# A change to a kernel

A Trainium2 kernel in Tile for eight cores. Each change is traced through the code before it is run; then its result is given, and at the end why.

## The inputs

From the reference program:

~~~python
D_MODEL = 1024
BATCH = 1
SEQ = 512
DEPTH = 1
GLA_HEADS = 4
GLA_DK = 128
GLA_DV = 256
GLA_GATE_RANK = 16
GLA_TAU = 16.0
GLA_CHUNK = 64
NSA_HEADS = 8
NSA_GROUPS = 2
NSA_REP = NSA_HEADS // NSA_GROUPS
NSA_DH = 64
NSA_CMP_LEN = 32
NSA_CMP_STRIDE = 16
NSA_SLC_LEN = 64
NSA_N_SEL = 16
NSA_WINDOW = 512
NSA_Q_BLOCK = 128
D_FF = 2816
RMS_EPS = 1e-6
NEG = -1e30
GLA_QK_W = GLA_HEADS * GLA_DK
GLA_V_W = GLA_HEADS * GLA_DV
NSA_Q_W = NSA_HEADS * NSA_DH
NSA_KV_W = NSA_GROUPS * NSA_DH
NSA_GATE_W = NSA_HEADS * 3
IN_SPLITS = (GLA_QK_W, GLA_QK_W, GLA_V_W, GLA_V_W, GLA_GATE_RANK,
             NSA_Q_W, NSA_KV_W, NSA_KV_W, NSA_KV_W, NSA_KV_W, NSA_KV_W, NSA_KV_W,
             NSA_GATE_W, D_MODEL, D_MODEL)
IN_WIDTH = 4 * GLA_QK_W // 2 + 2 * GLA_V_W + GLA_GATE_RANK + NSA_Q_W + 6 * NSA_KV_W + NSA_GATE_W + 2 * D_MODEL
kernel_name = 'gla_nsa_hybrid_block'
_drawn_inputs = setup_float32
def setup_float32(seed: int = 0) -> dict:
    key = jax.random.key(0)
    ks = jax.random.split(key, 24)
    f32 = jnp.float32
    def normal(k, shape, fan_in):
        return jax.random.normal(k, shape, f32) * (fan_in ** -0.5)
    def gain(k, shape):
        return 1.0 + 0.1 * jax.random.normal(k, shape, f32)
    Ld = DEPTH
    return {
        'x': jax.random.normal(ks[0], (BATCH, SEQ, D_MODEL), f32),
        'norm_mix_pre': gain(ks[1], (Ld, D_MODEL)),
        'norm_mix_post': gain(ks[2], (Ld, D_MODEL)),
        'norm_ffn_pre': gain(ks[3], (Ld, D_MODEL)),
        'norm_ffn_post': gain(ks[4], (Ld, D_MODEL)),
        'w_in': normal(ks[5], (Ld, D_MODEL, IN_WIDTH), D_MODEL),
        'gla_w_alpha2': normal(ks[6], (Ld, GLA_GATE_RANK, GLA_QK_W), GLA_GATE_RANK),
        'gla_b_alpha': 0.1 * jax.random.normal(ks[7], (Ld, GLA_QK_W), f32),
        'gla_norm_g': gain(ks[8], (Ld, GLA_DV)),
        'nsa_cmp_pe_k': 0.1 * jax.random.normal(ks[9], (Ld, NSA_CMP_LEN, NSA_DH), f32),
        'nsa_cmp_w1_k': normal(ks[10], (Ld, NSA_CMP_LEN * NSA_DH, NSA_DH), NSA_CMP_LEN * NSA_DH),
        'nsa_cmp_w2_k': normal(ks[11], (Ld, NSA_DH, NSA_DH), NSA_DH),
        'nsa_cmp_pe_v': 0.1 * jax.random.normal(ks[12], (Ld, NSA_CMP_LEN, NSA_DH), f32),
        'nsa_cmp_w1_v': normal(ks[13], (Ld, NSA_CMP_LEN * NSA_DH, NSA_DH), NSA_CMP_LEN * NSA_DH),
        'nsa_cmp_w2_v': normal(ks[14], (Ld, NSA_DH, NSA_DH), NSA_DH),
        'w_proj_gla': normal(ks[15], (Ld, GLA_V_W, D_MODEL), GLA_V_W),
        'w_proj_nsa': normal(ks[16], (Ld, NSA_Q_W, D_MODEL), NSA_Q_W),
        'w_out': normal(ks[17], (Ld, D_MODEL, D_MODEL), D_MODEL),
        'w_ffn_gate': normal(ks[18], (Ld, D_MODEL, D_FF), D_MODEL),
        'w_ffn_up': normal(ks[19], (Ld, D_MODEL, D_FF), D_MODEL),
        'w_ffn_down': normal(ks[20], (Ld, D_FF, D_MODEL), D_FF),
    }
def setup_float32(seed=0):
    import zlib
    import numpy as np
    out = dict(_drawn_inputs(seed))
    spreads = {}
    factors = {'nsa_cmp_pe_k': 8.0}
    for name, (base, spread) in spreads.items():
        noise = np.random.default_rng([zlib.crc32(name.encode()), seed]).standard_normal(out[name].shape)
        drawn = base * np.exp(spread * noise) if base else spread * noise
        out[name] = jnp.asarray(drawn.astype(out[name].dtype))
    for name, factor in factors.items():
        out[name] = (out[name] * factor).astype(out[name].dtype)
    return out
def setup_inputs():
    return {k: jnp.asarray(v).astype(jnp.bfloat16) for k, v in setup_float32(0).items()}
~~~

## The kernel

This version passes the check below.

~~~python
import ml_dtypes
import numpy as np
from concourse import mybir
import concourse.bass as bass
from concourse.masks import make_identity
AX = ("core_a", "core_b", "hbm")
BF = mybir.dt.bfloat16
F32 = mybir.dt.float32
ACTF = mybir.ActivationFunctionType
ALU = mybir.AluOpType
GROUPS = [list(range(8))]
def input_shard_spec():
    col = (None, None, AX)
    return {
        "x": (None, AX, None),
        "w_ffn_gate": col,
        "w_ffn_up": col,
        "w_proj_gla": col,
        "w_proj_nsa": col,
        "nsa_cmp_w1_k": (None, AX, None),
        "nsa_cmp_w1_v": (None, AX, None),
    }
def kernel(tc, ins, outs):
    nc = tc.nc
    x = ins["x"][0]
    w_in = ins["w_in"][0].rearrange("(k p) c -> p k c", p=128)
    pos = np.arange(512)
    endc = np.minimum(16 * np.arange(32) + 31, 511)
    rows = np.zeros((8, 3, 544), np.float32)
    for c in range(8):
        s = 2.0 ** -(c + 1)
        rows[c, 0, :] = 1.0
        rows[c, 1, :512] = s * 64 * (pos // 64)
        rows[c, 2, :512] = s * (pos % 64)
        rows[c, 1, 512:] = s * 64 * (endc // 64)
        rows[c, 2, 512:] = s * (endc % 64)
    rows_t = nc.inline_tensor(rows.astype(ml_dtypes.bfloat16), name="own_alibi_rows")
    q_idx = np.arange(128)[:, None]
    masks = np.zeros((128, 3, 128), np.float32)
    masks[:, 0, :] = np.where(np.arange(128)[None, :] <= q_idx, 0.0, -1e30)
    masks[:, 1, :] = np.where(q_idx <= np.arange(128)[None, :], 0.0, -1e30)
    for i in range(4):
        t = i * 128 + np.arange(128)[:, None]
        n = np.arange(32)[None, :]
        ok = (16 * n + 31 <= t) & (n < 31)
        masks[:, 2, i * 32:(i + 1) * 32] = np.where(ok, 0.0, -1e30)
    masks_t = nc.inline_tensor(masks.astype(ml_dtypes.bfloat16), name="own_masks")
    s_idx = np.arange(128)[:, None]
    c_idx = np.arange(128)[None, :]
    blk = ((s_idx // 64 == c_idx // 64) & (s_idx <= c_idx)).astype(np.float32)
    gmask_t = nc.inline_tensor(blk.astype(np.int16), name="own_gmask")
    pair = (np.arange(128)[:, None] % 64 == np.arange(128)[None, :] % 64).astype(np.float32)
    pair_t = nc.inline_tensor(pair, name="own_pair")
    row2 = (np.arange(128)[:, None] // 2 == np.arange(64)[None, :]).astype(np.float32)
    row2_t = nc.inline_tensor(row2, name="own_row2")
    import contextlib
    ENG = mybir.EngineType
    with contextlib.ExitStack() as st:
        P = st.enter_context(tc.sbuf_pool(name="p", bufs=1))
        PS = st.enter_context(tc.psum_pool(name="ps", bufs=8))
        def ps(shape, dtype=F32, name="bank"):
            return PS.tile(shape, dtype, name=name, tag="bank")
        TF = st.enter_context(tc.sbuf_pool(name="tf", bufs=8))
        E8 = st.enter_context(tc.sbuf_pool(name="e8", bufs=3))
        TB = st.enter_context(tc.sbuf_pool(name="tbp", bufs=4))
        W16 = st.enter_context(tc.sbuf_pool(name="w16", bufs=4))
        SM = st.enter_context(tc.sbuf_pool(name="smp", bufs=7))
        def sb(shape, dtype, name):
            return P.tile(shape, dtype, name=name)
        def tf(shape, dtype, name):
            return TF.tile(shape, dtype, name=name, tag="tf")
        def tb(shape, dtype, name):
            return TB.tile(shape, dtype, name=name, tag="tb")
        def e8(shape, dtype, name):
            return E8.tile(shape, dtype, name=name, tag="e8")
        def w16(shape, dtype, name):
            return W16.tile(shape, dtype, name=name, tag="w16")
        st.enter_context(tc.manual_schedule(engines={ENG.PE, ENG.DVE, ENG.Activation, ENG.SP, ENG.Pool}))
        DEP = mybir.DependencyInfo(mybir.DependencyClass.Sync, mybir.DependencyReason.DATA)
        issued = []
        def load(out, in_, depth=3, after=None):
            d = nc.sync.dma_start(out=out, in_=in_)
            if len(issued) >= depth:
                tc.add_manual_dep(d.ins, issued[-depth].ins.name, DEP, reason="bounded load queue")
            if after is not None:
                tc.add_manual_dep(d.ins, after.ins.name, DEP, reason="load behind an exchange")
            issued.append(d)
            return d
        def exchange(dst, src, **kw):
            with tc.collective(replica_groups=GROUPS, shared_outs=[dst], sems=1) as cc:
                (r,) = cc.sems
                inc = cc.remote_dma_broadcast_einops(dst, src, remote_sem=r, **kw)
                cc.wait_inc(r, inc, acquire=[dst])
        rbs = w16([128, 1320 + 8 * 468 + 1024 + 512], BF, "rbs")
        hTq = rbs[:, 5064:6088].rearrange("p (k t) -> p k t", k=8)
        x2 = rbs[:, 6088:6600]
        rb = rbs[:, 0:1320]
        sna = rbs[:, 1320:1320 + 8 * 84].rearrange("p (s c) -> p s c", s=8)
        snk = rbs[:, 1320 + 8 * 84:5064].rearrange("p (s c) -> p s c", s=8)
        colrows = sb([18, 128], BF, "colrows")
        w1s = sb([128, 4, 64], BF, "w1s")
        xo = sb([128, 512], BF, "xo")
        nc.sync.dma_start(out=x2, in_=x.rearrange("t (h c) -> (t h) c", h=2))
        nc.scalar.dma_start(out=colrows[0:8], in_=ins["norm_mix_pre"][0].rearrange("(k p) -> k p", p=128))
        nc.scalar.preload_act_table_set("natural_log_exp_and_others")
        pid = nc.sync.partition_id()
        head = pid // 2
        vpid = nc.vector.partition_id()
        vhead = vpid // 2
        vgrp4 = (vpid // 4) * 4
        vquart = vpid % 4
        nc.sync.dma_start(out=rb, in_=w_in[:, bass.ds(pid, 1), 3072:4392].rearrange("p o c -> p (o c)"))
        wk = sb([128, 8, 128], BF, "wk")
        load(wk[:], w_in[:, :, bass.ds(512 + head * 128, 128)])
        wq = sb([128, 8, 128], BF, "wq")
        wr = sb([128, 8, 128], BF, "wr")
        wtok = sb([128, 8, 132], BF, "wtok")
        wmg = sb([128, 8, 2, 128], BF, "wmg")
        ident = sb([128, 128], BF, "ident")
        make_identity(nc, ident[:])
        pairm = sb([128, 128], F32, "pairm")
        row2s = sb([128, 64], F32, "row2s")
        nc.gpsimd.dma_start(out=row2s[:], in_=row2_t[:])
        epsc = sb([128, 1], F32, "epsc")
        nc.gpsimd.memset(epsc[:], 1e-6)
        onesf = sb([128, 128], F32, "onesf")
        nc.gpsimd.memset(onesf[:], 1.0)
        nc.gpsimd.memset(sna[:, :, 83:84], 0.0)
        ones = sb([128, 1], BF, "ones")
        nc.gpsimd.memset(ones[:], 1.0)
        nc.sync.dma_start(out=colrows[8:16], in_=ins["norm_ffn_pre"][0].rearrange("(k p) -> k p", p=128))
        nc.sync.dma_start(out=colrows[16:17], in_=ins["gla_norm_g"][0:1, bass.ds((pid % 2) * 128, 128)])
        nc.sync.dma_start(out=colrows[17:18], in_=ins["gla_b_alpha"][0:1, bass.ds(head * 128, 128)])
        wal2 = sb([80, 128], BF, "wal2")
        nc.sync.dma_start(out=wal2[64:80], in_=ins["gla_w_alpha2"][0][:, bass.ds(head * 128, 128)])
        pes = sb([32, 128], BF, "pes")
        nc.sync.dma_start(out=pes[:, 0:64], in_=ins["nsa_cmp_pe_k"][0])
        nc.sync.dma_start(out=pes[:, 64:128], in_=ins["nsa_cmp_pe_v"][0])
        nc.sync.dma_start(out=w1s[0:64], in_=ins["nsa_cmp_w1_k"][0].rearrange("(l d) e -> d l e", d=64))
        nc.sync.dma_start(out=w1s[64:128], in_=ins["nsa_cmp_w1_v"][0].rearrange("(l d) e -> d l e", d=64))
        kaug = [sb([67, 512], BF, f"kaug{b}") for b in range(2)]
        kca = sb([67, 32], BF, "kca")
        arow = rows_t[bass.ds(pid, 1)].rearrange("o r n -> (o r) n")
        for b in range(2):
            nc.sync.dma_start(out=kaug[b][64:67, :], in_=arow[:, 0:512])
        nc.sync.dma_start(out=kca[64:67, :], in_=arow[:, 512:544])
        msk = sb([128, 3, 128], BF, "msk")
        nc.sync.dma_start(out=msk[:], in_=masks_t[:])
        gmask = sb([128, 128], mybir.dt.int16, "gmask")
        nc.sync.dma_start(out=gmask[:], in_=gmask_t[:])
        w2bd = sb([128, 64], BF, "w2bd")
        nc.sync.dma_start(out=w2bd[0:64], in_=ins["nsa_cmp_w2_k"][0])
        nc.sync.dma_start(out=w2bd[64:128], in_=ins["nsa_cmp_w2_v"][0])
        hT = e8([128, 4, 2, 8, 64], BF, "hT")
        snk4 = snk.rearrange("p (g r) c -> p g r c", g=2)
        kvv = rb[:, 528:1296].rearrange("p (s g d) -> p s g d", s=6, g=2)
        wra = sb([128, 8, 84], BF, "wra")
        wrk = sb([128, 8, 384], BF, "wrk")
        w1all = sb([128, 8, 256], BF, "w1all")
        kvall = sb([128, 8, 384], BF, "kvall")
        kvm = sb([128, 384], BF, "kvm")
        w1v = w1all[:].rearrange("p r (l e) -> p (r l) e", l=4)
        first = st.enter_context(contextlib.ExitStack())
        cc0 = first.enter_context(tc.collective(replica_groups=GROUPS, shared_outs=[*[hT[:, j] for j in range(4)], wra[:], wrk[:], w1all[:], kvall[:]], sems=8))
        def send(cc, i, dst, src, **kw):
            inc = cc.remote_dma_broadcast_einops(dst, src, remote_sem=cc.sems[i], **kw)
            cc.wait_inc(cc.sems[i], inc, acquire=[dst])
        idle = sb([128, 512], BF, "idle")
        nc.vector.memset(idle[:].bitcast(mybir.dt.int32), 0)
        def warm(n, cols_=512):
            wb = ps([128, 512], F32, "warm")
            for _ in range(n):
                nc.tensor.matmul(wb[:, 0:cols_], lhsT=idle[:, 0:128], rhs=idle[:, 0:cols_], start=True, stop=True)
        KO = (0, 4, 1, 5, 2, 6, 3, 7)
        cols = sb([128, 18], F32, "cols")
        ss0 = sb([128, 1], F32, "ss0")
        warm(2)
        cps = ps([128, 8], BF, "cps")
        tps = []
        for q in range(2):
            tp = ps([128, 2, 128], BF, "tp")
            for jj in range(2):
                j = 2 * q + jj
                nc.tensor.transpose(tp[:, jj], x2[:, 128 * j:128 * j + 128], ident[:])
            tps.append(tp)
        nc.tensor.transpose(cps[:], colrows[0:8], ident[0:8, 0:8])
        junk0 = tf([128, 512], BF, "junk0")
        nc.scalar.activation(out=junk0[:], in_=x2, func=ACTF.Square, accum_out=ss0[:])
        nc.vector.tensor_copy(out=cols[:, 0:8], in_=cps[:])
        dss = sb([128, 64], F32, "dss")
        nc.vector.tensor_scalar(out=dss[:], in0=row2s[:], scalar1=ss0[:], scalar2=None, op0=ALU.mult)
        prow = ps([128, 64], F32, "prow")
        nc.tensor.matmul(prow[:], lhsT=onesf[:], rhs=dss[:], start=True, stop=True)
        warm(7)
        rrow = sb([128, 64], F32, "rrow")
        nc.scalar.activation(out=rrow[:], in_=prow[:], func=ACTF.Ln, scale=1.0 / 1024, bias=epsc[:])
        nc.scalar.activation(out=rrow[:], in_=rrow[:], func=ACTF.Exp, scale=-0.5)
        g1 = cols[:, 0:8].rearrange("p (h j) -> p j h", h=2)
        hraw = tf([128, 2, 4, 64], F32, "hraw")
        for q in range(2):
            nc.vector.tensor_tensor(out=hraw[:, q].rearrange("p (j h) t -> p j h t", h=2), in0=tps[q][:].rearrange("p j (t h) -> p j h t", h=2), in1=g1[:, 2 * q:2 * q + 2].unsqueeze(3).to_broadcast([128, 2, 2, 64]), op=ALU.mult)
        hmine = sb([128, 2, 4, 64], BF, "hmine")
        for q in range(2):
            nc.vector.tensor_tensor(out=hmine[:, q], in0=hraw[:, q], in1=rrow[:].unsqueeze(1).to_broadcast([128, 4, 64]), op=ALU.mult)
            for jj in range(2):
                send(cc0, 2 * q + jj, hT[:, 2 * q + jj], hmine[:, q, 2 * jj:2 * jj + 2], repeat="R p k t -> S p k R t")
        def hk(n):
            return hT[:, n // 2, n % 2].rearrange("p r t -> p (r t)")
        nc.vector.tensor_copy(out=sna[:, :, 0:64], in_=rb[:, 16:528].rearrange("p (s c) -> p s c", s=8))
        nc.vector.tensor_copy(out=sna[:, :, 64:80], in_=rb[:, 0:16].unsqueeze(1).to_broadcast([128, 8, 16]))
        nc.vector.tensor_copy(out=sna[:, :, 80:83], in_=rb[:, 1296:1320].rearrange("p (s c) -> p s c", s=8))
        send(cc0, 4, wra[:], sna, rearrange="R p S c -> S p R c")
        for n, s in enumerate((2, 4, 0, 1, 3, 5)):
            packed = nc.vector.tensor_copy(out=snk4[:, :, :, 64 * n:64 * n + 64], in_=kvv[:, s].unsqueeze(2).to_broadcast([128, 2, 4, 64]))
        send(cc0, 5, wrk[:], snk, rearrange="R p S c -> S p R c")
        load(wq[:], w_in[:, :, bass.ds(head * 128, 128)], after=packed)
        load(wr[:], w_in[:, :, bass.ds(2048 + pid * 128, 128)])
        load(wtok[:, :, 0:128], w_in[:, :, bass.ds(1024 + pid * 128, 128)])
        kvc = sb([128, 528], BF, "kvc")
        kvc0 = sb([128, 512], BF, "kvc0")
        q1 = sb([67, 512], BF, "q1")
        q2 = [sb([67, 512], BF, f"q2{b}") for b in range(2)]
        nc.gpsimd.memset(q1[64:67], 1.0)
        nc.gpsimd.memset(q1[64:65], 0.0)
        for b in range(2):
            nc.gpsimd.memset(q2[b][64:67], 1.0)
        nc.gpsimd.memset(kca[0:64], 0.0)
        rstm = sb([128, 8, 64], BF, "rstm")
        nc.gpsimd.memset(rstm[:], 1.0)
        nc.gpsimd.memset(rstm[:, :, 0:1], 0.0)
        vaug = sb([128, 4, 2, 65], BF, "vaug")
        nc.gpsimd.memset(vaug[:, :, :, 64:65], 1.0)
        attn = sb([128, 512], BF, "attn")
        nc.gpsimd.memset(attn[:].bitcast(mybir.dt.int32), 0)
        vcbd = sb([128, 4, 65], BF, "vcbd")
        nc.gpsimd.memset(vcbd[:], 0.0)
        for i in range(4):
            nc.gpsimd.memset(vcbd[32 * i:32 * i + 32, i, 64:65], 1.0)
        hs = sb([128, 32], BF, "hs")
        nc.gpsimd.memset(hs[:], 0.0)
        def projT(w, m, name, out=None, ks=range(8)):
            out = ps([m, 512], F32, name) if out is None else out
            for n in ks:
                nc.tensor.matmul(out[:], lhsT=w(KO[n]), rhs=hk(n), start=(n == 0), stop=(n == 7))
            return out
        nm = [sb([128, 4], BF, f"nm{b}") for b in range(2)]
        def maxrow(b):
            pm = ps([128, 512], F32, "pm")
            for i in range(4):
                nc.tensor.matmul(pm[64:65, 128 * i:128 * i + 128], lhsT=nm[b][:, i:i + 1], rhs=ident[:], start=True, stop=True)
            nc.scalar.copy(out=q2[b][64:65, :], in_=pm[64:65, :])
        v_sb = sb([128, 4, 128], BF, "v_sb")
        ge = sb([128, 4, 3], F32, "ge")
        def ptok(i):
            tok = slice(128 * i, 128 * i + 128)
            pt = ps([128, 131], F32, "pt")
            for n in range(8):
                nc.tensor.matmul(pt[:], lhsT=hk(n)[:, tok], rhs=wtok[:, KO[n], 0:131], start=(n == 0), stop=(n == 7))
            nc.vector.tensor_copy(out=v_sb[:, i], in_=pt[:, 0:128])
            nc.scalar.activation(out=ge[:, i], in_=pt[:, 128:131], func=ACTF.Exp, scale=-1.0)
        def pass2(b):
            pts = []
            ta, tb_, tc_ = [ps([128, 512], F32, "s2") for _ in range(3)]
            s2s = [ta[:, 0:512], tb_[:, 0:384], tc_[:, 0:256], tb_[:, 384:512]]
            for j in (0, 1, 3, 2):
                n = 512 - 128 * j
                nc.tensor.matmul(s2s[j], lhsT=kaug[b][:, 128 * j:128 * j + 128], rhs=q2[b][:, 128 * j:512], start=True, stop=False, skip_group_check=True)
                nc.tensor.matmul(s2s[j][:, 0:128], lhsT=ident[:], rhs=msk[:, 1, :], start=False, stop=True, skip_group_check=True)
            for j in range(4):
                pj = sb([128, 512 - 128 * j], BF, f"P{b}{j}")
                nc.scalar.activation(out=pj[:], in_=s2s[j], func=ACTF.Exp)
                pts.append(pj)
            return pts
        O = [None] * 3
        wgt = sb([128, 3, 4], F32, "wgt")
        osum = [sb([128, 4, 64], F32, f"osum{b}") for b in range(3)]
        obf = sb([128, 4, 64], BF, "obf")
        def pv(b, pts):
            O[1 + b] = ps([128, 4, 65], F32, f"O{1 + b}")
            for i in range(4):
                for j in range(i + 1):
                    nc.tensor.matmul(O[1 + b][:, i], lhsT=pts[j][:, 128 * (i - j):128 * (i - j) + 128], rhs=vaug[:, j, b], start=(j == 0), stop=(j == i))
        def weigh(*bs):
            ls = {b: sb([128, 4], F32, f"l{b}") for b in bs}
            for b in bs:
                nc.vector.tensor_scalar(out=ls[b][:], in0=O[b][:, :, 64], scalar1=1e-30, scalar2=None, op0=ALU.max)
            for b in bs:
                nc.vector.scalar_tensor_tensor(out=ls[b][:], in0=ge[:, :, b], scalar=1.0, in1=ls[b][:], op0=ALU.add, op1=ALU.mult)
            for b in bs:
                nc.vector.reciprocal(out=wgt[:, b], in_=ls[b][:])
            for b in bs:
                nc.vector.tensor_mul(out=osum[b][:], in0=O[b][:, :, 0:64], in1=wgt[:, b].unsqueeze(2).to_broadcast([128, 4, 64]))
        def sigm(out, src, name):
            e = tf([128, 512], F32, name + "_e")
            nc.scalar.activation(out=e[:], in_=src, func=ACTF.Exp, scale=-1.0)
            nc.scalar.activation(out=e[:], in_=e[:], func=ACTF.Ln, bias=1.0)
            nc.scalar.activation(out=out, in_=e[:], func=ACTF.Exp, scale=-1.0)
        SHIFT = 1.0 / 16
        kvg = kvall[:, bass.ds(vgrp4, 4), :]
        t = {}
        def mm8(out, lhs, rhs):
            for n in range(8):
                nc.tensor.matmul(out, lhsT=lhs(KO[n], n), rhs=rhs(KO[n], n), start=(n == 0), stop=(n == 7))
        def act(out, in_, func, **kw):
            nc.scalar.activation(out=out, in_=in_, func=func, **kw)
        pk = projT(lambda k: wk[:, k], 128, "pk")
        cps2 = ps([128, 18], BF, "cps2")
        nc.tensor.transpose(cps2[:], colrows[:], ident[0:18, 0:18])
        ppe = ps([128, 32], BF, "ppe")
        nc.tensor.transpose(ppe[:], pes[:], ident[0:32, 0:32])
        nc.vector.tensor_copy(out=hTq, in_=hT[:].rearrange("p j h r t -> p (j h) (r t)")[:, :, bass.ds(vquart * 128, 128)])
        nc.vector.tensor_copy(out=cols[:, 8:18], in_=cps2[:, 8:18])
        nc.vector.tensor_copy(out=kvc[:, 512:528], in_=ppe[:, 16:32])
        nc.vector.tensor_copy(out=kvc0[:, 496:512], in_=ppe[:, 0:16])
        pnq = projT(lambda k: wra[:, k, 0:80], 80, "pnq")
        aT = tb([80, 512], BF, "aT")
        nc.vector.tensor_copy(out=aT[64:80], in_=pnq[64:80])
        pkq = ps([128, 3, 128], F32, "pkq")
        mm8(pkq[:, 0], lambda k, n: wrk[:, k, 0:128], lambda k, n: hTq[:, n])
        pz = ps([128, 512], F32, "pz")
        nc.tensor.matmul(pz[:], lhsT=wal2[64:80], rhs=aT[64:80], start=True, stop=True)
        mm8(pkq[:, 1], lambda k, n: wrk[:, k, 128:256], lambda k, n: hTq[:, n])
        mm8(pkq[:, 2], lambda k, n: hTq[:, n], lambda k, n: wrk[:, k, 256:384])
        zabs = tf([128, 512], F32, "zabs")
        act(zabs[:], pz[:], ACTF.Abs, bias=cols[:, 17:18])
        zmin = tf([128, 512], F32, "zmin")
        nc.vector.tensor_scalar(out=zmin[:], in0=pz[:], scalar1=cols[:, 17:18], scalar2=0.0, op0=ALU.add, op1=ALU.min)
        ze = tf([128, 512], F32, "ze")
        act(ze[:], zabs[:], ACTF.Exp, scale=-1.0)
        kvdone = nc.vector.tensor_copy(out=kvm[:], in_=pkq[:].rearrange("p a b -> p (a b)"))
        send(cc0, 7, kvall[:], kvm[:], repeat="R p c -> S p R c")
        send(cc0, 6, w1all[:], w1s[:].rearrange("p l e -> p (l e)"), repeat="R p c -> S p R c")
        first.close()
        zl = tf([128, 512], F32, "zl")
        act(zl[:], ze[:], ACTF.Ln, bias=1.0)
        nc.scalar.mul(out=q1[0:64], in_=pnq[0:64], mul=0.125)
        nc.gpsimd.tensor_copy(out=wtok[:, :, 128:131], in_=wra[:, :, 80:83])
        for b in range(2):
            nc.gpsimd.tensor_copy(out=q2[b][0:64], in_=q1[0:64])
        for hf in range(2):
            nc.gpsimd.dma_start(out=xo[64 * hf:64 * hf + 64, :], in_=x[:, 512 * hf:512 * hf + 512])
        nc.gpsimd.dma_start(out=pairm[:], in_=pair_t[:])
        la = tf([128, 512], F32, "la")
        ladone = nc.vector.tensor_sub(out=la[:], in0=zmin[:], in1=zl[:])
        for j, base in enumerate((4392, 5416)):
            load(wmg[:, :, j, :], w_in[:, :, bass.ds(base + pid * 128, 128)], after=ladone)
        wpg = sb([128, 8, 128], BF, "wpg")
        load(wpg[:], ins["w_proj_gla"][0].rearrange("(k p) c -> p k c", p=128))
        wpn = sb([128, 8, 128], BF, "wpn")
        for hf in range(2):
            load(wpn[64 * hf:64 * hf + 64], ins["w_proj_nsa"][0].rearrange("(k p) c -> p k c", p=64))
        wo = w16([128, 8, 1024], BF, "wo")
        def load_wo(lo, hi, after=None):
            for i in range(lo, hi):
                load(wo[:, i], ins["w_out"][0].rearrange("(k p) c -> p k c", p=128)[:, i], after=after if i == lo else None)
        load_wo(0, 2)
        gpm = sb([128, 512], BF, "gpm")
        gpf = sb([128, 512], BF, "gpf")
        wfg = sb([128, 8, 384], BF, "wfg")
        wfu = sb([128, 8, 352], BF, "wfu")
        FT = ((0, 128), (128, 128), (256, 96))
        wd = [w16([128, 8, 1024], BF, f"wd{j}") for j in range(3)]
        wdv = ins["w_ffn_down"][0].rearrange("(r f) c -> f r c", f=352)
        def load_down(j, after=None, rs=range(8)):
            f0, fn = FT[j]
            for i in rs:
                load(wd[j][0:fn, i], wdv[f0:f0 + fn, i], depth=3, after=after if i == rs[0] else None)
        bcum = tf([128, 512], F32, "bcum")
        nc.vector.tensor_tensor_scan(out=bcum[:], data0=rstm[:].rearrange("p a b -> p (a b)"), data1=la[:], initial=0.0, op0=ALU.mult, op1=ALU.add)
        eb = sb([128, 512], F32, "eb")
        enb = tf([128, 512], F32, "enb")
        act(enb[:], bcum[:], ACTF.Exp, scale=-SHIFT)
        act(eb[:], bcum[:], ACTF.Exp, scale=SHIFT)
        pq = projT(lambda k: wq[:, k], 128, "pq")
        ke = sb([128, 512], BF, "ke")
        nc.vector.tensor_mul(out=ke[:], in0=pk[:], in1=enb[:])
        qe = sb([128, 512], BF, "qe")
        nc.vector.scalar_tensor_tensor(out=qe[:], in0=pq[:], scalar=128.0 ** -0.5, in1=eb[:], op0=ALU.mult, op1=ALU.mult)
        for t_, nm_ in ((gpm, "norm_mix_post"), (gpf, "norm_ffn_post")):
            for hf in range(2):
                nc.gpsimd.dma_start(out=t_[64 * hf:64 * hf + 64, :], in_=ins[nm_][0:1, 512 * hf:512 * hf + 512].to_broadcast([64, 512]))
        def group_keys():
            for b in range(2):
                nc.vector.tensor_copy(out=kaug[b][0:64].rearrange("p (r t) -> p r t", r=4), in_=kvall[64 * b:64 * b + 64, bass.ds(vgrp4, 4), 0:128])
        def group_cmp():
            group_values()
            nc.vector.tensor_copy(out=kvc[:, 0:512].rearrange("p (r t) -> p r t", r=4), in_=kvg[:, :, 128:256])
            nc.vector.tensor_copy(out=kvc0[:, 0:496], in_=kvc[:, 0:496])
        def group_values():
            nc.vector.tensor_copy(out=vaug[:, :, :, 0:64], in_=kvg[:, :, 256:384].rearrange("p r (b d) -> p r b d", b=2))
        def s1mm(b, mid=None):
            ta, tb_, tc_ = [ps([128, 512], F32, "s1") for _ in range(3)]
            t["s1", b] = [ta[:, 384:512], tb_[:, 0:256], ta[:, 0:384], tc_[:, 0:512]]
            for i in (2, 0, 1, 3):
                n = 128 * (i + 1)
                if i == 3 and mid:
                    mid()
                s1 = t["s1", b][i]
                nc.tensor.matmul(s1, lhsT=q1[:, 128 * i:128 * i + 128], rhs=kaug[b][:, 0:n], start=True, stop=False, skip_group_check=True)
                nc.tensor.matmul(s1[:, n - 128:n], lhsT=ident[:], rhs=msk[:, 0, :], start=False, stop=True, skip_group_check=True)
        def s1max(b, i):
            nc.vector.tensor_reduce(out=nm[b][:, i:i + 1], in_=t["s1", b][i], axis=mybir.AxisListType.X, op=ALU.max, negate=True)
        Tn = [SM.tile([128, 128], F32, name=f"T{n}", tag="T") for n in range(7)]
        Sb = [sb([128, 128], BF, f"S{n}") for n in range(7)]
        dcol = lambda m: eb[:, 64 * m + 63:64 * m + 64]
        def updates():
            t["pu"] = [ps([128, 4, 128], F32, "pu") for _ in range(2)]
            for n in range(7):
                b0 = 64 * (n % 2)
                nc.tensor.matmul(t["pu"][n % 2][:, n // 2], lhsT=keT[b0:b0 + 64, n // 2], rhs=v_sb[b0:b0 + 64, n // 2], start=True, stop=True)
        def chain(n):
            pu = t["pu"][n % 2][:, n // 2]
            if n == 0:
                nc.vector.tensor_copy(out=Tn[0][:], in_=pu)
            else:
                nc.vector.scalar_tensor_tensor(out=Tn[n][:], in0=Tn[n - 1][:], scalar=dcol(n - 1), in1=pu, op0=ALU.mult, op1=ALU.add)
            act(Sb[n][:], Tn[n][:], ACTF.Copy, scale=dcol(n))
        uall = e8([128, 8, 512], BF, "uall")
        onall = e8([128, 8, 256], BF, "onall")
        ssa = sb([128, 8, 4], F32, "ssa")
        mixr = sb([128, 8, 64], BF, "mixr")
        second = st.enter_context(contextlib.ExitStack())
        cc1 = second.enter_context(tc.collective(replica_groups=GROUPS, shared_outs=[ssa[:], uall[:], onall[:], mixr[:]], sems=4))
        pr = projT(lambda k: wr[:, k], 128, "pr")
        group_keys()
        sre = tf([128, 512], F32, "sre")
        sr = tf([128, 512], F32, "sr")
        prc = tf([128, 512], F32, "prc")
        act(sre[:], pr[:], ACTF.Exp, scale=-1.0)
        nc.scalar.copy(out=prc[:], in_=pr[:])
        ptok(0)
        ptok(1)
        group_cmp()
        pke = ps([128, 4, 128], BF, "pke")
        for i in range(4):
            nc.tensor.transpose(pke[:, i], ke[:, 128 * i:128 * i + 128], ident[:])
        keT = sb([128, 4, 128], BF, "keT")
        nc.scalar.copy(out=keT[:], in_=pke[:])
        ptok(2)
        ptok(3)
        act(sre[:], sre[:], ACTF.Ln, bias=1.0)
        act(sr[:], sre[:], ACTF.Exp, scale=-1.0)
        nc.gpsimd.tensor_mul(out=sr[:], in0=sr[:], in1=prc[:])
        pat = ps([128, 512], F32, "pat")
        for i in range(4):
            sl = slice(128 * i, 128 * i + 128)
            nc.tensor.matmul(pat[:, sl], lhsT=ke[:, sl], rhs=qe[:, sl], start=True, stop=True)
        nc.vector.copy_predicated(attn[:].rearrange("p (a b) -> p a b", a=4), gmask[:].unsqueeze(1).to_broadcast([128, 4, 128]), pat[:].rearrange("p (a b) -> p a b", a=4))
        updates()
        s1mm(0)
        for n in range(7):
            chain(n)
        ph = ps([128, 32], F32, "ph")
        for l in range(32):
            for a in (0, 64):
                src = kvc0[a:a + 64, l:l + 497] if l < 16 else kvc[a:a + 64, l:l + 497]
                nc.tensor.matmul(ph[a:a + 64, :], lhsT=w1v[a:a + 64, l], rhs=src.rearrange("p (o n) -> p o n", o=1)[:, 0, ::16], start=(l == 0), stop=(l == 31))
        gsg = sb([128, 2, 512], BF, "gsg")
        pm_ = projT(lambda k: wmg[:, k, 0], 128, "pmg")
        hb = sb([128, 1], F32, "hb")
        nc.vector.tensor_copy(out=hb[:], in_=ph[:, 31:32])
        h1 = sb([128, 31], F32, "h1")
        nc.vector.tensor_scalar(out=h1[:], in0=ph[:, 0:31], scalar1=hb[:], scalar2=None, op0=ALU.add)
        he = sb([128, 31], F32, "he")
        act(he[:], h1[:], ACTF.Exp, scale=-1.0)
        act(he[:], he[:], ACTF.Ln, bias=1.0)
        act(he[:], he[:], ACTF.Exp, scale=-1.0)
        mg0 = tf([128, 512], F32, "mg0")
        act(mg0[:], pm_[:], ACTF.Exp, scale=-1.0)
        s1max(0, 2)
        s1max(0, 0)
        nc.vector.tensor_mul(out=hs[:, 0:31], in0=h1[:], in1=he[:])
        s1max(0, 1)
        s1max(0, 3)
        po = ps([128, 512], F32, "po")
        for i in range(4):
            sl = slice(128 * i, 128 * i + 128)
            nc.tensor.matmul(po[:, sl], lhsT=v_sb[:, i], rhs=attn[:, sl], start=(i == 0), stop=False, skip_group_check=True)
        for n in range(1, 8):
            cs = slice(64 * n, 64 * n + 64)
            nc.tensor.matmul(po[:, cs], lhsT=Sb[n - 1][:], rhs=qe[:, cs], start=False, stop=(n == 7), skip_group_check=True)
        osq = tb([128, 512], BF, "osq")
        act(osq[:], po[:], ACTF.Square)
        maxrow(0)
        ssm = sb([128, 4], F32, "ssm")
        def mid():
            t["pss"] = ps([128, 192], F32, "pss")
            for i in range(4):
                nc.tensor.matmul(t["pss"][:, i:i + 1], lhsT=osq[:, 128 * i:128 * i + 128], rhs=ones[:], start=True, stop=True)
        s1mm(1, mid)
        pss = t["pss"]
        s1max(1, 2)
        s1max(1, 0)
        ssmdone = nc.vector.tensor_copy(out=ssm[:], in_=pss[:, 0:4])
        send(cc1, 0, ssa[:], ssm[:], repeat="R p c -> S p R c")
        load_wo(2, 8, ssmdone)
        nc.tensor.matmul(pss[0:64, 64:96], lhsT=w2bd[0:64], rhs=hs[0:64], start=True, stop=True)
        for i in range(4):
            nc.tensor.matmul(pss[32 * i:32 * i + 32, 128:192], lhsT=hs[64:128], rhs=w2bd[64:128], start=True, stop=True)
        ug = tf([128, 512], F32, "ug")
        nc.vector.scalar_tensor_tensor(out=ug[:], in0=po[:], scalar=cols[:, 16:17], in1=sr[:], op0=ALU.mult, op1=ALU.mult)
        nc.vector.tensor_copy(out=kca[0:64, 0:31], in_=pss[0:64, 64:95])
        s1max(1, 1)
        s1max(1, 3)
        pts0 = pass2(0)
        psc = ps([128, 4, 32], F32, "psc")
        nc.tensor.matmul(psc[:], lhsT=ident[:], rhs=msk[:, 2, :], start=True, stop=False, skip_group_check=True)
        for i in range(4):
            nc.tensor.matmul(psc[:, i], lhsT=q1[:, 128 * i:128 * i + 128], rhs=kca[:], start=False, stop=(i == 3), skip_group_check=True)
        maxrow(1)
        ms = sb([128, 4], F32, "gms")
        nc.vector.tensor_add(out=ms[:], in0=ssa[:, bass.ds(vhead * 2, 1), :].rearrange("p o c -> p (o c)"), in1=ssa[:, bass.ds(vhead * 2 + 1, 1), :].rearrange("p o c -> p (o c)"))
        mc = sb([128, 4], F32, "mc")
        nc.vector.reduce_max(out=mc[:], in_=psc[:], axis=mybir.AxisListType.X)
        nc.vector.tensor_scalar(out=mc[:], in0=mc[:], scalar1=-1e20, scalar2=None, op0=ALU.max)
        sc = sb([128, 4, 32], F32, "sc")
        nc.vector.tensor_sub(out=sc[:], in0=psc[:], in1=mc[:].unsqueeze(2).to_broadcast([128, 4, 32]))
        grs = sb([128, 4], F32, "grs")
        act(grs[:], ms[:], ACTF.Ln, scale=1.0 / 256, bias=epsc[:])
        act(grs[:], grs[:], ACTF.Exp, scale=-0.5)
        pv(0, pts0)
        nc.vector.tensor_mul(out=vcbd[:, :, 0:64], in0=pss[:, 128:192].unsqueeze(1).to_broadcast([128, 4, 64]), in1=vcbd[:, :, 64:65].to_broadcast([128, 4, 64]))
        grb = tb([128, 4, 128], BF, "grb")
        nc.vector.tensor_copy(out=grb[:], in_=grs[:].unsqueeze(2).to_broadcast([128, 4, 128]))
        pc = sb([128, 128], BF, "pc")
        act(pc[:], sc[:].rearrange("p a b -> p (a b)"), ACTF.Exp)
        pts1 = pass2(1)
        prb = ps([128, 512], F32, "prb")
        for i in range(4):
            nc.tensor.matmul(prb[:, 128 * i:128 * i + 128], lhsT=grb[:, i], rhs=ident[:], start=True, stop=True)
        u = sb([128, 512], BF, "u")
        weigh(1)
        nc.vector.tensor_mul(out=u[:], in0=prb[:], in1=ug[:])
        send(cc1, 1, uall[:], u[:], repeat="R p c -> S p R c")
        ppc = ps([128, 128], BF, "ppc")
        nc.tensor.transpose(ppc[:], pc[:], ident[:])
        pcT = sb([128, 128], BF, "pcT")
        nc.vector.tensor_copy(out=pcT[:], in_=ppc[:])
        O[0] = ps([128, 4, 65], F32, "O0")
        pv(1, pts1)
        nc.tensor.matmul(O[0][:].rearrange("p a b -> p (a b)"), lhsT=pcT[:], rhs=vcbd[:].rearrange("p a b -> p (a b)"), start=True, stop=True)
        act(mg0[:], mg0[:], ACTF.Ln, bias=1.0)
        act(gsg[:, 0], mg0[:], ACTF.Exp, scale=-1.0)
        pm2_ = projT(lambda k: wmg[:, k, 1], 128, "pmg")
        weigh(2, 0)
        sigm(gsg[:, 1], pm2_[:], "mg1")
        nc.scalar.preload_act_table_set("abs_reciprocal_sqrt_and_small")
        nc.vector.tensor_add(out=osum[1][:], in0=osum[1][:], in1=osum[2][:])
        nc.vector.tensor_add(out=obf[:], in0=osum[0][:], in1=osum[1][:])
        pot = ps([128, 2, 128], BF, "pot")
        for i in range(4):
            h0 = 64 * (i // 2)
            nc.tensor.transpose(pot[h0:h0 + 64, i % 2], obf[:, i], ident[:])
        onT = tb([128, 256], BF, "onT")
        onTdone = nc.vector.tensor_copy(out=onT[:], in_=pot[:].rearrange("p a b -> p (a b)"))
        send(cc1, 2, onall[:], onT[:], repeat="R p c -> S p R c")
        for i in range(4):
            load(wfg[:, 2 * i:2 * i + 2, 0:352], ins["w_ffn_gate"][0].rearrange("(k p) c -> p k c", p=128)[:, 2 * i:2 * i + 2], after=onTdone if i == 0 else None)
            load(wfu[:, 2 * i:2 * i + 2], ins["w_ffn_up"][0].rearrange("(k p) c -> p k c", p=128)[:, 2 * i:2 * i + 2])
        warm(3)
        pg = ps([128, 512], F32, "pg")
        for r in range(8):
            nc.tensor.matmul(pg[:], lhsT=wpg[:, r], rhs=uall[:, r], start=(r == 0), stop=(r == 7))
        t1 = tb([128, 512], BF, "t1")
        nc.vector.tensor_mul(out=t1[:], in0=gsg[:, 0], in1=pg[:])
        mix = tb([128, 512], BF, "mix")
        t2 = tb([128, 512], BF, "t2")
        pn = [ps([128, 256], F32, "pn") for _ in range(2)]
        for r in range(8):
            for hf in range(2):
                rows_ = slice(64 * hf, 64 * hf + 64)
                nc.tensor.matmul(pn[hf][:], lhsT=wpn[rows_, r], rhs=onall[rows_, r], start=(r == 0), stop=(r == 7))
        for hf in range(2):
            tk = slice(256 * hf, 256 * hf + 256)
            nc.vector.tensor_mul(out=t2[:, tk], in0=gsg[:, 1, tk], in1=pn[hf][:])
        for hf in range(2):
            tk = slice(256 * hf, 256 * hf + 256)
            mixed = nc.vector.tensor_add(out=mix[:, tk], in0=t1[:, tk], in1=t2[:, tk])
        warm(9)
        send(cc1, 3, mixr[:], mix[:].rearrange("p (s t) -> p s t", s=8), rearrange="R p S t -> S p R t")
        second.close()
        load_down(0, mixed)
        nc.gpsimd.tensor_copy(out=wfg[:, :, 352:384], in_=wfu[:, :, 320:352])
        CH = [slice(256 * q, 256 * q + 256) for q in range(2)]
        def tall(out, lhs, w, q, first=True, last=True):
            for r in range(8):
                for hf in range(2):
                    nc.tensor.matmul(out[64 * hf:64 * hf + 64, :], lhsT=lhs[:, r], rhs=w[:, r, 512 * hf + 256 * q:512 * hf + 256 * q + 256], start=(first and r == 0), stop=(last and r == 7))
        def rstd_of(srcs, name, mid=None):
            ss = sb([128, 2], F32, name + "_ss")
            junk = tf([128, 512], BF, name + "_junk")
            for q in range(2):
                nc.scalar.activation(out=junk[:, CH[q]], in_=srcs[q], func=ACTF.Square, accum_out=ss[:, q:q + 1])
            if mid:
                mid()
            p2 = ps([128, 1], F32, name + "_ps")
            for q in range(2):
                nc.tensor.matmul(p2[:], lhsT=pairm[:], rhs=ss[:, q:q + 1], start=(q == 0), stop=(q == 1))
            rs = sb([128, 1], F32, name + "_rs")
            nc.scalar.activation(out=rs[:], in_=p2[:], func=ACTF.Abs_reciprocal_sqrt, scale=1.0 / 1024, bias=epsc[:])
            return rs
        py = [ps([128, 256], F32, "py") for _ in range(2)]
        for q in range(2):
            tall(py[q], mixr, wo, q)
        pyg = tf([128, 512], F32, "pyg")
        def gained(out, src, g):
            for q in range(2):
                nc.vector.tensor_mul(out=out[:, CH[q]], in0=src[q][:], in1=g[:, CH[q]])
        warm(2)
        rs1 = rstd_of([p[:] for p in py], "n1", lambda: gained(pyg, py, gpm))
        warm(3)
        x1b = tb([128, 512], BF, "x1b")
        h2t = e8([128, 4, 2, 8, 64], BF, "h2t")
        h2 = [h2t[:, j] for j in range(4)]
        def h2k(k):
            return h2[k % 4][:, k // 4].rearrange("p r t -> p (r t)")
        def ffmm(out, w, j, ks):
            for n in ks:
                k = KO[n]
                nc.tensor.matmul(out[:], lhsT=w[:, k, 128 * j:128 * j + 128], rhs=h2k(k), start=(n == 0), stop=(n == 7))
        g3 = cols[:, 8:16].rearrange("p (h j) -> p j h", h=2)
        x1 = sb([128, 512], F32, "x1")
        diag = sb([64, 64], F32, "diag")
        rsm = sb([128, 64], F32, "rsm")
        rsb = tf([128, 8, 64], F32, "rsb")
        with tc.collective(replica_groups=GROUPS, shared_outs=[*h2, rsb[:]], sems=5) as cc:
            for q in range(2):
                nc.vector.scalar_tensor_tensor(out=x1b[:, CH[q]], in0=pyg[:, CH[q]], scalar=rs1[:], in1=xo[:, CH[q]], op0=ALU.mult, op1=ALU.add)
            for q in range(2):
                tp = ps([128, 2, 2, 64], BF, "h2_tp")
                for jj in range(2):
                    j = 2 * q + jj
                    nc.tensor.transpose(tp[:, jj], x1b[:, 128 * j:128 * j + 128], ident[:])
                mine = sb([128, 2, 2, 64], BF, f"h2_mine{q}")
                minedone = nc.vector.tensor_tensor(out=mine[:], in0=tp[:], in1=g3[:, 2 * q:2 * q + 2].unsqueeze(3).to_broadcast([128, 2, 2, 64]), op=ALU.mult)
                for jj in range(2):
                    send(cc, 2 * q + jj, h2[2 * q + jj], mine[:, jj], repeat="R p k t -> S p k R t")
            nc.vector.scalar_tensor_tensor(out=x1[:], in0=pyg[:], scalar=rs1[:], in1=xo[:], op0=ALU.mult, op1=ALU.add)
            rs2 = rstd_of([x1b[:, c] for c in CH], "n2", lambda: warm(5))
            nc.vector.tensor_scalar(out=diag[:], in0=ident[0:64, 0:64], scalar1=rs2[0:64], scalar2=None, op0=ALU.mult)
            pgs = [None] * 3
            pus2 = [None] * 3
            pgs[0] = ps([128, 512], F32, "pgt")
            pus2[0] = ps([128, 512], F32, "pup")
            for n in range(0, 4, 2):
                ffmm(pgs[0], wfg, 0, (n, n + 1))
                ffmm(pus2[0], wfu, 0, (n, n + 1))
            prs = ps([128, 64], F32, "prs")
            nc.tensor.matmul(prs[:], lhsT=onesf[0:64], rhs=diag[:], start=True, stop=True)
            nc.vector.tensor_copy(out=rsm[:], in_=prs[:])
            inc = cc.remote_dma_broadcast_einops(rsb[:], rsm[:], remote_sem=cc.sems[4], repeat="R p t -> S p R t")
            cc.wait_inc(cc.sems[4], inc, acquire=[rsb[:]])
        load_down(1, minedone)
        load_down(2)
        nc.scalar.preload_act_table_set("silu_and_others")
        rsb2 = rsb[:].rearrange("p r t -> p (r t)")
        acts = [sb([128, 8, 64], BF, f"ar{j}") for j in range(3)]
        third = st.enter_context(contextlib.ExitStack())
        cc2 = third.enter_context(tc.collective(replica_groups=GROUPS, shared_outs=[acts[j][0:FT[j][1]] for j in range(3)], sems=3))
        def gate_up(j):
            if j == 0:
                for n in range(4, 8, 2):
                    ffmm(pgs[0], wfg, 0, (n, n + 1))
                    ffmm(pus2[0], wfu, 0, (n, n + 1))
                return
            pgs[j] = ps([128, 512], F32, "pgt")
            ffmm(pgs[j], wfg, j, range(8))
            if j == 1:
                pus2[j] = ps([128, 512], F32, "pup")
                ffmm(pus2[j], wfu, j, range(8))
                return
            pus2[j] = ps([128, 256], F32, "pup")
            for n in range(8):
                k = KO[n]
                for hf in range(2):
                    nc.tensor.matmul(pus2[j][64 * hf:64 * hf + 64], lhsT=wfu[:, k, 256:320], rhs=h2k(k)[:, 256 * hf:256 * hf + 256], start=(n == 0), stop=(n == 7))
        def glu(j):
            fn = FT[j][1]
            gs = tf([128, 512], F32, f"gs{j}")
            nc.vector.tensor_mul(out=gs[0:fn], in0=pgs[j][0:fn], in1=rsb2[0:fn])
            sg = tf([128, 512], F32, f"sg{j}")
            nc.scalar.activation(out=sg[0:fn], in_=gs[0:fn], func=ACTF.Silu)
            nc.vector.tensor_mul(out=sg[0:fn], in0=sg[0:fn], in1=rsb2[0:fn])
            ac = tb([128, 512], BF, f"ac{j}")
            if j < 2:
                nc.vector.tensor_mul(out=ac[:], in0=pus2[j][:], in1=sg[:])
            else:
                nc.vector.tensor_mul(out=ac[64:96], in0=pgs[j][96:128], in1=sg[64:96])
                for hf in range(2):
                    tk = slice(256 * hf, 256 * hf + 256)
                    nc.vector.tensor_mul(out=ac[0:64, tk], in0=pus2[j][64 * hf:64 * hf + 64], in1=sg[0:64, tk])
            send(cc2, j, acts[j][0:fn], ac[0:fn].rearrange("p (s t) -> p s t", s=8), rearrange="R p S t -> S p R t")
        pf = [None]
        def down(j):
            fn = FT[j][1]
            if j == 0:
                pf[0] = [ps([128, 256], F32, "pf") for _ in range(2)]
            for q in range(2):
                tall(pf[0][q], acts[j][0:fn], wd[j][0:fn], q, first=(j == 0), last=(j == 2))
        gate_up(0)
        glu(0)
        gate_up(1)
        glu(1)
        gate_up(2)
        glu(2)
        down(0)
        third.close()
        nc.scalar.preload_act_table_set("abs_reciprocal_sqrt_and_small")
        down(1)
        down(2)
        pf = pf[0]
        pfg = tf([128, 512], F32, "pfg")
        rs3 = rstd_of([p[:] for p in pf], "n3", lambda: gained(pfg, pf, gpf))
        yb = tb([128, 512], BF, "yb")
        nc.vector.scalar_tensor_tensor(out=yb[:], in0=pfg[:], scalar=rs3[:], in1=x1[:], op0=ALU.mult, op1=ALU.add)
        fin = e8([128, 8, 512], BF, "fin")
        ov = outs[0][0].rearrange("(r t) (h c) -> h t r c", r=8, h=2)
        with tc.collective(replica_groups=GROUPS, shared_outs=[fin[0:64], fin[64:128]], sems=2) as cc:
            for hf in range(2):
                sl = slice(64 * hf, 64 * hf + 64)
                inc = cc.remote_dma_broadcast_einops(fin[sl], yb[sl], remote_sem=cc.sems[hf], repeat="R p c -> S p R c")
                cc.wait_inc(cc.sems[hf], inc, acquire=[fin[sl]])
        for hf, eng in ((0, nc.sync), (1, nc.scalar)):
            eng.dma_start(out=ov[hf], in_=fin[64 * hf:64 * hf + 64])
~~~

## The check

Each version is built for the chip and then run in the instruction-level simulator with its race detector on. The run must end, and the outputs must be finite and agree with the reference within bounds. A version can fail by a data race, a semaphore race, a deadlock, NaN or inf, wrong values, a read of memory that it has not written, or a refusal by the build. The simulator fills memory that was never written with NaN and refuses most reads of bytes that still belong to an earlier tile. Tile gives a tile its slot at its first write; tiles of one tag take their slots in the order in which the code first writes them, while other ready work may be reordered; a deadlock over slots is found when the kernel is built.

## Change 1, to the kernel above

~~~diff
--- before.py
+++ after.py
@@ -2,6 +2,7 @@
 import numpy as np
 from concourse import mybir
 import concourse.bass as bass
+from concourse.libnrt import PhysicalAddress, get_dma_mask_from_physical, logical_to_physical_core_id
 from concourse.masks import make_identity
 AX = ("core_a", "core_b", "hbm")
 BF = mybir.dt.bfloat16
@@ -715,10 +716,16 @@
         nc.vector.scalar_tensor_tensor(out=yb[:], in0=pfg[:], scalar=rs3[:], in1=x1[:], op0=ALU.mult, op1=ALU.add)
         fin = e8([128, 8, 512], BF, "fin")
         ov = outs[0][0].rearrange("(r t) (h c) -> h t r c", r=8, h=2)
-        with tc.collective(replica_groups=GROUPS, shared_outs=[fin[0:64], fin[64:128]], sems=2) as cc:
-            for hf in range(2):
-                sl = slice(64 * hf, 64 * hf + 64)
-                inc = cc.remote_dma_broadcast_einops(fin[sl], yb[sl], remote_sem=cc.sems[hf], repeat="R p c -> S p R c")
-                cc.wait_inc(cc.sems[hf], inc, acquire=[fin[sl]])
+        with tc.collective(replica_groups=GROUPS, shared_outs=[fin[:]], sems=1) as cc:
+            for arm in tc.SwitchCoreId([ENG.Pool], n=512):
+                rank = arm.logical % 8
+                src = int(arm) % 128
+                dst = logical_to_physical_core_id(arm.logical - rank, arm.node_id_4)
+                pa = PhysicalAddress.from_phys(dst, node_id=arm.node_id_4)
+                mask = get_dma_mask_from_physical(src, dst)
+                cc.remote_dma(fin[:, rank], yb[:], remote_sem=cc.sems[0], pid=pa.pnc, routing_id=pa.rid, dma_engine_mask=mask)
+                if rank == 0:
+                    total = sum(bin(get_dma_mask_from_physical(logical_to_physical_core_id(arm.logical + r, arm.node_id_4), dst)).count("1") for r in range(8))
+                    cc.wait_inc(cc.sems[0], total, acquire=[fin[:]])
         for hf, eng in ((0, nc.sync), (1, nc.scalar)):
             eng.dma_start(out=ov[hf], in_=fin[64 * hf:64 * hf + 64])
~~~

### Trace

1. The diff, in order.
   - Hunk 1 adds an import of `PhysicalAddress`, `get_dma_mask_from_physical` and `logical_to_physical_core_id`.
   - Hunk 2, first part: the last collective's `shared_outs` goes from the two halves of `fin` to `fin[:]`, and `sems` from 2 to 1.
   - Hunk 2, second part: the two `remote_dma_broadcast_einops` calls and their two `wait_inc` calls are removed. A `tc.SwitchCoreId([ENG.Pool], n=512)` loop replaces them, with one `remote_dma` per arm and one `wait_inc` under `if rank == 0`.
   - Unchanged around it: the `fin` allocation (pool `e8`, tag `e8`, bufs 3), the writer of `yb`, and the two final `dma_start` lines that read `fin`.

2. Shapes of the new copy. `yb` is [128, 512] bf16. `fin` is [128, 8, 512], so `fin[:, rank]` is [128, 512]: 1024 bytes per partition, at offset 1024*rank. Rank 0 covers bytes 0 to 1023, rank 3 covers 3072 to 4095 and rank 7 covers 7168 to 8191. The old broadcast `repeat="R p c -> S p R c"` put sender R's `yb` at `fin[:, R]`, which is the same layout. Eight distinct writers fill one `fin` without overlap. Operand shapes close.

3. Which core receives? `rank = arm.logical % 8` and `dst = logical_to_physical_core_id(arm.logical - rank, arm.node_id_4)`. For logical 0, `arm.logical - rank` is 0. For logical 3 it is 3-3 = 0. For logical 7 it is 7-7 = 0. Every arm of the group therefore has the same `dst`, the core of rank 0. The `pid=pa.pnc, routing_id=pa.rid` of each `remote_dma` come from that `dst`. No arm names another destination. The removed calls addressed all eight members of `GROUPS`, since their pattern had both an `R` and an `S` axis.

4. Semaphore arithmetic on rank 0. Each sender's mask is `get_dma_mask_from_physical(src, dst)`. The total sums the set bits over `r in range(8)` with rank 0's `dst`, taking each source as `logical_to_physical_core_id(arm.logical + r, ...)`. In the sender's arm the source is `int(arm) % 128`. Do the two forms give the same physical number? The helpers' bodies are not printed, so that equality is left open. With equal numbers, eight increments sum to the waited total, and the wait can be met only when all eight senders have landed. One semaphore shared by eight DMAs is sound for a wait on the full sum, because the Trainium skill's DMA page warns against intermediate values and makes only the full count meaningful. No fault is shown here.

5. Can the write reach rank 0 too early, while `fin`'s slot is still another tile's? `fin[:]` is in `shared_outs`, just as the old halves were, and the receiver's readiness is part of the collective. All eight senders run inside the same `with`. `yb` is written by the vector engine before the `with`, and `remote_dma` names it as its source. The printed code gives no unordered pair here.

6. The waits that went away. Before, every core executed `cc.wait_inc(cc.sems[hf], inc, acquire=[fin[sl]])` for `hf` 0 and 1, so every core had its 64-partition half filled before its output DMA. Now the only `wait_inc` is under `if rank == 0`. On the arms of ranks 1 to 7 there is no `wait_inc` at all. Nothing would raise their `sems[0]` either, since step 3 shows that no DMA is sent to them. A missing increment therefore does not hang them: nothing there waits.

7. Who writes `fin` on ranks 1 to 7 before the first read? Three candidates exist in the code.
   - The local `remote_dma` in that core's arm has its destination at rank 0, so it writes no local byte.
   - Another core's `remote_dma` also targets rank 0.
   - A memset or local copy into `fin`: there is none after `fin = e8(...)`.

   So on seven of eight cores no byte of `fin` is written under that name.

8. Do those cores read it? The last lines are `for hf, eng in ((0, nc.sync), (1, nc.scalar)):` with `eng.dma_start(out=ov[hf], in_=fin[64 * hf:64 * hf + 64])`. They stand outside the `SwitchCoreId` loop and under no condition on rank. Every core runs both trips: hf 0 reads partitions 0 to 63 and hf 1 reads partitions 64 to 127, each over all eight 1024-byte columns. Cores 1 to 7 thus read 8192 bytes per partition that nobody filled.

9. What lies in those bytes? Tag `e8` has three slots, and its tiles in order of first write are `hT`, `uall`, `onall`, `h2t`, `fin`. The first three take the three slots. `h2t` takes the first one freed, `hT`'s after its last readers, and `fin` takes another freed one. `uall` was last read by the `pg` matmuls and `onall` by the `pn` matmuls. On ranks 1 to 7 that slot still holds the earlier tile's data: `uall` fills 8192 bytes per partition, while `onall` fills 8*256*2 = 4096. In either case the bytes are not `fin`'s. The stated simulator refuses most reads of bytes that still belong to an earlier tile.

10. Could the output of those cores be irrelevant? Each core has its own `outs[0]` and previously wrote the whole of it. Whether the check compares only one core's copy is not printed. The read itself takes place on each core regardless of which copy is compared, and the refusal concerns the read. Could one program-level record of the `remote_dma` mark `fin` as written on every core? That would be builder behaviour not shown; the printed lines leave seven cores without the data.

11. Engine legality. The new sends sit on Pool, with SBUF on both ends and bf16 on both sides, so there is no cast and no PSUM operand. `ENG.Pool` is among the manually scheduled engines. `n=512` against `arm.logical` and `int(arm) % 128` only enumerates arms. No space changes. Nothing is refused on the printed lines.

12. Weighing. On rank 0 the layout and the count hold together. On ranks 1 to 7 the output DMAs read a `fin` that no instruction wrote, in a slot last owned by `uall` or `onall`. That holds on every schedule, because the absent writer is not a question of timing. If the simulator let the read through, the same cores would give outputs that disagree, which would be a later form of the same fault. The remaining route to a pass is that only rank 0's copy matters and ownership is tracked for the program as a whole. The forecast is a read of memory that still holds another tile's data.

Verdict before the run: it reads memory that it has not written, or goes out of bounds (chance of passing: 33 in 100).

### Result

The version read memory that it had not written, or went out of bounds.

~~~text
concourse.bass_interp.WorkerFailure: Worker process crashed during simulation: 3 (exit code 1), 4 (exit code 1), 5 (exit code 1), 6 (exit code 1)
Worker 3 raised RuntimeError: Attempt to read data for sbuf tensor fin_1218 (id: 169) accessed memory that's potentially conflicting with
- uall_410 (line 76, id: 97)
(The other workers' errors are in this exception's `raised`, and on stderr.)
~~~

## Why change 1 failed

Another version passed the same check. Against the failing version:

~~~diff
--- before.py
+++ after.py
@@ -698,6 +698,8 @@
                 pf[0] = [ps([128, 256], F32, "pf") for _ in range(2)]
             for q in range(2):
                 tall(pf[0][q], acts[j][0:fn], wd[j][0:fn], q, first=(j == 0), last=(j == 2))
+        fin = e8([128, 8, 512], BF, "fin")
+        nc.gpsimd.memset(fin[:].bitcast(mybir.dt.int32), 0)
         gate_up(0)
         glu(0)
         gate_up(1)
@@ -714,7 +716,6 @@
         rs3 = rstd_of([p[:] for p in pf], "n3", lambda: gained(pfg, pf, gpf))
         yb = tb([128, 512], BF, "yb")
         nc.vector.scalar_tensor_tensor(out=yb[:], in0=pfg[:], scalar=rs3[:], in1=x1[:], op0=ALU.mult, op1=ALU.add)
-        fin = e8([128, 8, 512], BF, "fin")
         ov = outs[0][0].rearrange("(r t) (h c) -> h t r c", r=8, h=2)
         with tc.collective(replica_groups=GROUPS, shared_outs=[fin[:]], sems=1) as cc:
             for arm in tc.SwitchCoreId([ENG.Pool], n=512):
~~~

Every arm computes `dst` as `logical_to_physical_core_id(arm.logical - rank, arm.node_id_4)`, which is the rank 0 core, so all eight `cc.remote_dma(fin[:, rank], yb[:], ...)` land in rank 0's `fin`. Ranks 1 to 7 receive nothing and hold no other writer of `fin`. `cc.wait_inc` only declares a count; after the join the dependents wait for the largest announced total, with the other arms padded up to it, so these cores do not hang. They reach `in_=fin[64 * hf:64 * hf + 64]` and read.

Tag `e8` has three slots: `hT`, `uall` and `onall` take them, then `h2t`, then `fin` in the slot of `uall`. The message names that pair on worker 3; workers 4, 5 and 6 likely failed the same way. The deciding rule is in the check's statement and the message: the simulator refuses most reads of bytes that still belong to an earlier tile, and the read by these output DMAs is one of them.

The repair creates `fin` earlier and writes it on every core with `nc.gpsimd.memset(fin[:].bitcast(mybir.dt.int32), 0)`. That only gives the bytes an owner: ranks 1 to 7 then store zeros. As this passes, the check evidently does not compare their copies. On a chip (not run) the failing version would store stale `uall` bytes on those cores, likely harmless to the copy compared.

The trace in hindsight. The forecast was right, and for the right cause: steps 3, 7 and 8 decided it, and step 9 named `uall` as one of two candidates for the earlier tile, leaving it open between `uall` and `onall`.

Step 6 is false in "every core executed `cc.wait_inc`" and "nothing there waits": the call only declares a count, and the output DMAs after the join wait for the largest total over the arms, which the join pads on ranks 1 to 7. For the same reason "Nothing would raise their `sems[0]` either" is false: no DMA raises it there, but the join's padding does. No hang still follows, because of that padding and not because a wait is absent.

Step 12's "outputs that disagree, which would be a later form of the same fault" is not borne out: the passing version stores zeros on those cores and passes. That also settles step 10's doubt about which copy counts. Step 4's equality of source numbers was left open; the simulator pass supports the sum there.

To carry over. When an all-core broadcast becomes a gather to one core, check on every other core who writes the destination tile before code outside the rank condition reads it; a padded wait lets that read proceed without any data.
